# A change to a kernel

A Trainium2 kernel in Tile. Each change is traced through the code before it is run; then its result is given, and at the end why.

## The inputs

From the reference program:

~~~python
D_MODEL = 1024
BATCH = 1
SEQ = 1024
DEPTH = 1
M_HEADS = 4
M_V_DIM = 128
M_QK_DIM = 64
M_CHUNK = 64
A_HEADS = 8
A_HEAD_DIM = 64
WINDOWS = (128, 512, 2048)
DILATIONS = (1, 4, 16)
ROT_DIM = A_HEAD_DIM // 4
ROPE_THETA = 500000.0
MIX_WIDTH = M_HEADS * M_V_DIM + A_HEADS * A_HEAD_DIM
IN_SPLITS = (M_HEADS * M_QK_DIM, M_HEADS * M_QK_DIM, M_HEADS * M_V_DIM, M_HEADS * M_V_DIM,
             4 * M_HEADS, A_HEADS * A_HEAD_DIM, A_HEADS * A_HEAD_DIM, A_HEADS * A_HEAD_DIM)
IN_COLS = sum(IN_SPLITS)
D_FF = 2816
N_MOD = 9
HALF_STEP = 0.5
EPS = 1e-6
NEG_INF = -1e30
DEPTH_2 = 2
HEAD_DIM = 64
ATTN_W = D_MODEL // 2
N_Q_HEADS = ATTN_W // HEAD_DIM
N_KV_HEADS = N_Q_HEADS // 4
GQA_GROUP = N_Q_HEADS // N_KV_HEADS
KV_W = N_KV_HEADS * HEAD_DIM
CONV_W = D_MODEL // 4
CONV_HEADS = CONV_W // HEAD_DIM
CONV_K = 3
FFT_W = D_MODEL // 4
FFT_GROUP_DIM = 64
FFT_GROUPS = FFT_W // FFT_GROUP_DIM
MIX_W = ATTN_W + CONV_W + FFT_W
IN_W = sum(IN_SIZES)
GRID_W = 64
def setup_inputs(seed=0):
    out = dict(first_inputs(seed))
    for name, value in second_inputs(seed + 1).items():
        if name != "x":
            out[name + "_2"] = value
    return out
def setup_inputs(seed=0):
    import zlib
    import numpy as np
    out = dict(_drawn_inputs(seed))
    spreads = {}
    factors = {'g_ffn1': 8.0,
     'g_mix': 7.952,
     'g_q': 8.0,
     'g_k': 8.0,
     'g_mh': 51.436,
     'g_ffn2': 8.0,
     'g_final': 2.763,
     'b_ada_2': 8.0,
     'q_gain_2': 8.0,
     'k_gain_2': 8.0,
     'ln_b_2': 3.898}
    for name, (base, spread) in spreads.items():
        noise = np.random.default_rng([zlib.crc32(name.encode()), seed]).standard_normal(out[name].shape)
        drawn = base * np.exp(spread * noise) if base else spread * noise
        out[name] = __import__('jax').numpy.asarray(drawn.astype(out[name].dtype))
    for name, factor in factors.items():
        out[name] = (out[name] * factor).astype(out[name].dtype)
    return out
~~~

## The kernel

This version passes the check below. Parts that the changes do not touch are left out, as marked.

~~~python
import math
from contextlib import ExitStack
import numpy as np
import concourse.bass as bass
import concourse.tile as tile
from concourse import mybir
from concourse._compat import with_exitstack
F32 = mybir.dt.float32
F32R = mybir.dt.float32r
BF = mybir.dt.bfloat16
AF = mybir.ActivationFunctionType
OP = mybir.AluOpType
# ... lines 13 to 15 left out
P = 128
T = 1024
HT = 512
# ... lines 19 to 25 left out
NEG = -1.0e30
# ... lines 27 to 29 left out
HALVES = (slice(0, HT), slice(HT, T))
VEC = {}
def _vec_layout():
    at = 0
    for name, n in (("c", 8), ("b_ada", 72), ("g_ffn1", 8), ("g_mix", 8), ("g_ffn2", 8), ("g_final", 8),
                    ("g_mh", 4), ("g_q", 1), ("g_k", 1), ("gate_bias", 1), ("c_2", 8), ("b_ada_2", 48),
                    ("q_gain_2", 2), ("k_gain_2", 2), ("conv_w_2", 12), ("ln_g_2", 16), ("ln_b_2", 16)):
# ... lines 37 to 40 left out
class Pipe:
    def __init__(self):
        self.live, self.side = [], []
    def step(self):
        self.live = [g for g in self.live if next(g, self) is not self]
    def start(self, g):
        if next(g, self) is not self:
# ... lines 48 to 50 left out
    def go(self, g, parts=1):
        self.step()
        self.start(g)
        for i in range(parts):
# ... lines 55 to 104 left out
class Stream:
    def __init__(self, it, rate):
        self.it, self.rate, self.due, self.held = iter(it), rate, 0.0, None
    def feed(self, pipe):
        self.due = min(self.due + self.rate, 1 + self.rate)
        while self.due >= 1:
            g = self.held or next(self.it, None)
            self.held = None
            if g is None:
# ... lines 114 to 121 left out
    def items(self):
        if self.held:
            yield self.held
        yield from self.it
class Weights:
    def __init__(self, b, views, dve=False):
        self.b, self.views, self.dve = b, views, dve
        self.load = b.fetch_w
        self.stg, self.w = [], []
    def fetch(self, n):
        while len(self.stg) < min(n, len(self.views)):
            self.stg.append(self.load(*self.views[len(self.stg)]))
    def split(self, n):
        while len(self.w) < min(n, len(self.views)):
            self.fetch(len(self.w) + 1)
            i = len(self.w)
            self.w.append(self.b.split_w(self.stg[i], self.dve))
            self.stg[i] = None
    def begin(self, n=1):
        self.fetch(n + 2)
        self.split(n)
    def get(self, i, ahead=1):
        self.split(i + 1)
        if ahead:
            self.fetch(i + 3 + ahead)
            self.split(i + 1 + ahead)
        return self.w[i]
class Build:
    NU = 43
# ... lines 151 to 157 stand in the diff
        self.PS = ctx.enter_context(tc.tile_pool(name="pp", bufs=1, space=PSUM))
        self.D = ctx.enter_context(tc.tile_pool(name="dr", bufs=1, space=DRAM))
        self.epoch = None
        self.epoch_ins = []
        self.preload = None
        self.pipe = Pipe()
        self.ready = set()
    def U(self, dt=F32, shape=(P, T), name="u"):
        return self.S.tile(list(shape), dt, name=name, tag="u", bufs=self.NU)
    def pair(self, name="pair"):
        return self.U(F32R, (P, 2, HT), name)
    def half(self, dt=F32, name="hf"):
        return self.S.tile([P, HT], dt, name=name, tag="hf", bufs=self.NH)
    def small(self, shape, dt=F32, name="small", bufs=1):
        return self.S.tile(list(shape), dt, name=name, tag=name, bufs=bufs)
    def ps(self, shape=(P, HT), dt=F32):
        return self.PS.tile(list(shape), dt, name="ps", tag="ps", bufs=8)
    def dram(self, shape, name):
        return self.D.tile(list(shape), F32, name=name, tag=name, bufs=1)
    def use_set(self, name):
# ... lines 178 to 182 left out
        if self.preload is not None and not self.epoch_ins:
# ... lines 184 to 188 left out
    def act(self, out, in_, func, **kw):
        self.use_set(SILU if func == AF.Silu else EXPLOG)
        i = self.nc.scalar.activation(out, in_, func, **kw)
        self._after(i.ins, self.preload)
        self.epoch_ins.append(i.ins)
    def copy(self, out, in_, scale=1.0):
        self.nc.scalar.activation(out, in_, AF.Copy, scale=scale)
    def recip(self, out, in_):
        self.act(out, in_, AF.Ln)
        self.act(out, out, AF.Exp, scale=-1.0)
    def sigmoid(self, out, in_):
        self.act(out, in_, AF.Exp, scale=-1.0)
        self.act(out, out, AF.Ln, bias=1.0)
        self.act(out, out, AF.Exp, scale=-1.0)
    def rsqrt(self, out, in_, scale, eps_col):
        self.act(out, in_, AF.Ln, bias=self.eps[:, eps_col:eps_col + 1], scale=scale)
        self.act(out, out, AF.Exp, scale=-0.5)
    def split(self, src, hi, lo, dve=False):
        if dve:
            self.nc.vector.tensor_copy(hi, src)
        else:
            self.copy(hi, src)
        self.nc.vector.tensor_tensor(lo, src, hi.bitcast(F32), OP.subtract)
# ... lines 212 to 214 left out
    def load(self, dst, src):
        self.nc.sync.dma_start(dst.bitcast(F32) if dst.dtype == F32R else dst, src)
# ... lines 217 to 232 left out
    def split_w(self, s, dve=False):
        hi = self.U(F32R, s.shape, "wh")
        lo = self.U(F32R, s.shape, "wl")
        self.split(s, hi, lo, dve)
# ... lines 237 to 240 left out
    def gemm(self, ps, w, col, H, h, parts=1, ks=None):
        n = len(H)
        mm = self.nc.tensor.matmul
        for k in ks or range(n):
            wh, wl = (t[:, k, col:col + P] for t in w)
            rh, rl = H[k][h][:, 0], H[k][h][:, 1]
            mm(ps, wh, rh, start=k == 0, stop=False)
            mm(ps, wh, rl, start=False, stop=False)
            mm(ps, wl, rh, start=False, stop=k == n - 1)
            if k < n - 1 and (k + 1) * parts % n == 0:
                yield
    def new_h(self, n=NK):
        return [[None, None] for _ in range(n)]
    def whole(self, H, h):
        return lambda: (id(H), h) in self.ready
    def consts(self):
        nc, a = self.nc, self.a
        self.idr = self.small([P, P], F32R, name="ident")
        self.ident = self.idr.bitcast(F32)
        f = self.half(name="identf")
        nc.sync.dma_start(f[:, :P], a["c_ident"])
        nc.vector.tensor_copy(self.idr, f[:, :P])
        self.vec = self.small([P, NVEC], name="vec")
        nc.sync.dma_start(self.vec, a["vec"])
# ... lines 265 to 274 stand in the diff
        self.zeror = self.small([P, P], F32R, name="zeror")
        nc.vector.memset(self.zeror.bitcast(F32), 0.0)
        self.alt = self.small([P, 2], F32R, name="alt")
        alt = self.small([P, 2], name="altf")
        nc.sync.dma_start(alt, a["c_alt"])
        nc.vector.tensor_copy(self.alt, alt)
        self.mod = self.small([P, 72], name="mod")
        self.mod2 = self.small([P, 48], name="mod2")
        self.coef = self.small([P, 64], name="coef")
    def v(self, name, i=None):
        at, n = VEC[name]
        return self.vec[:, at:at + n] if i is None else self.vec[:, at + i:at + i + 1]
    def load_x(self, h):
        nc = self.nc
        x = self.a["x"].rearrange("o (t p) f -> p (o t) f", p=P)
        if h == 0:
            self.X = [self.U(name="x") for _ in range(NK)]
        xin, r = [self.U(name="xin") for _ in range(4)], self.small([P, 4], name="rx", bufs=2)
        for t in range(4):
            self.load(xin[t], x[:, 4 * h + t, :])
        yield
        sq, diag, rstd = self.U(name="sq"), self.half(name="diag"), self.half(name="rstd")
# ... lines 297 to 303 left out
        self.rsqrt(r, r, 1.0 / T, 0)
# ... lines 305 to 308 left out
        self.copy(rstd, self.total(diag))
        yield rstd
    def ada_start(self, w, c, bias, out, c0):
        mm = self.nc.tensor.matmul
        ts = []
        for q in range(4):
            ts.append(self.U(F32, (P, 2, 512), "adaw"))
            self.load(ts[q], w[c0 // HT][:, 2 * q:2 * q + 2])
        yield
        ps, f, row = self.ps(), c0 // P, self.half(name="adarow")
# ... lines 319 to 322 left out
        ps = self.ps()
        for j in range(4):
            mm(ps[:, 2 * j:2 * j + 2], row[0:1, j * P:(j + 1) * P], self.ones[0:1, 0:2], start=True, stop=True)
        self.nc.vector.tensor_tensor(out[:, f:f + 4], ps[:, 0:8:2], bias[:, f:f + 4], OP.add)
    def norm_start(self, X, r, a, s, H):
        ts = [self.half(name="xhat") for _ in range(NK)]
# ... lines 329 to 331 left out
        for i in range(2):
            for k in range(4 * i, 4 * i + 4):
                H[k][0] = p = self.pair("H")
                ak, sk = a[:, k:k + 1], s[:, k:k + 1]
                self.nc.scalar.activation(p[:, 0], ts[k], AF.Identity, bias=sk, scale=ak)
                t = self.half(name="t")
# ... lines 338 to 340 left out
    def ada(self, w, c, bias, out, c0, row=None, ahead=False, late=0):
        nc = self.nc
        def load(q):
            t = self.U(F32, (P, 2, 512), "adaw")
            self.load(t, w[c0 // HT][:, 2 * q:2 * q + 2])
            return t
# ... lines 347 to 349 left out
        acc = self.half(name="adacc")
# ... lines 351 to 360 left out
        if row is not None:
            b = self.half(name="brow")
            self.load(b[0:1], row[1])
            for _ in range(late):
                yield
            ps = self.total(acc)
            yield
            nc.vector.scalar_tensor_tensor(b[0:1], ps[0:1], 1.0, b[0:1], OP.add, OP.add)
            self.store(row[0], b[0:1])
            return
        for _ in range(late):
            yield
        ps = self.ps([P, 4, P])
        for j in range(4):
            nc.tensor.transpose(ps[:, j], acc[:, j * P:(j + 1) * P], self.ident)
        for _ in range(late):
            yield
        f = c0 // P
        nc.vector.tensor_reduce(out[:, f:f + 4], ps, AX.X, OP.add)
        nc.vector.tensor_tensor(out[:, f:f + 4], out[:, f:f + 4], bias[:, f:f + 4], OP.add)
    def add_sq(self, acc, x, first):
        if first:
            self.nc.scalar.activation(acc, x, AF.Square)
        else:
# ... lines 385 to 390 stand in the diff
        return ps
    def modulate(self, t, s, H, k, h):
        H[k][h] = p = self.pair("H")
        self.nc.scalar.activation(p[:, 0], t, AF.Identity, bias=s)
        self.nc.vector.scalar_tensor_tensor(p[:, 1], t, s, p[:, 0].bitcast(F32), OP.add, OP.subtract)
# ... lines 396 to 405 stand in the diff
            self.modulate(t, s[:, k:k + 1], H, k, h)
            if k in (1, 4):
                yield
        self.ready.add((id(H), h))
    def combine(self, H, B):
        nc = self.nc
        v = nc.vector.tensor_tensor
        for n in ("t1", "t2", "t3", "t4"):
            B[n] = [None] * 4
        for k in range(4):
            x = {}
            for n, i, h in (("11", k, 0), ("12", k, 1), ("22", 4 + k, 1), ("21", 4 + k, 0)):
                x[n] = self.half(name="hs")
                p = H[i][h].bitcast(F32)
                v(x[n], p[:, 0], p[:, 1], OP.add)
            yield
            yield
            t = {n: self.half(name="ht") for n in ("t1", "t2", "t3", "t4")}
            for n, a, b, op in (("t3", x["22"], x["12"], OP.subtract), ("t2", t["t3"], x["11"], OP.add),
# ... lines 425 to 427 left out
            for n in ("t2", "t1", "t3", "t4"):
                B[n][k] = p = self.pair("T")
                self.split(t[n], p[:, 0], p[:, 1])
# ... lines 431 to 439 left out
    def products(self, pairs, view, B, post, beside, ready):
# ... lines 441 to 450 left out
        def sums(n):
            for d, (name, a, b, op) in self.SUMS.items():
                if (n - d) % 7 == 0 and 0 <= (n - d) // 7 < len(pairs):
                    i = (n - d) // 7
                    Wr[i, name] = t = self.half(name="ws")
                    nc.gpsimd.tensor_tensor(t, Wr[i, a], Wr[i, b], op)
        def prep(n):
            sums(n)
            if 0 <= n < len(seq):
                i, j = seq[n]
                W[n] = p = self.pair("W")
                self.split(Wr[i, self.SEVEN[j][0]], p[:, 0], p[:, 1])
# ... lines 463 to 470 left out
        for n, (i, j) in enumerate(seq):
# ... lines 472 to 486 left out
            if j in (0, 2, 3):
                c = self.half(name="pc")
# ... lines 489 to 493 left out
            else:
                c = self.half(name="pq")
# ... lines 496 to 499 left out
    def ffn(self, H, X, XD, wgu, wdown, gate, fill, done, late, squares=True, begin=False):
# ... lines 501 to 514 left out
        wd.load = lambda i, grp: self.fetch_rows(wdown[i], grp)
        def gu(f, h, ahead=2, parts=1):
            pg, pu = self.ps(), self.ps()
            yield from self.gemm(pg, ws.get(order[f, 0], ahead), 0, H, h, parts)
            if parts > 1:
                yield
            yield from self.gemm(pu, ws.get(order[f, 1], ahead), 0, H, h, parts)
            yield
            yield from swiglu(f, h, pg, pu)
        def spill(f, h, e):
            p = self.pair("act")
            self.split(e, p[:, 0], p[:, 1])
# ... lines 527 to 530 left out
        def swiglu(f, h, pg, pu):
            e = self.half(name="e")
# ... lines 533 to 536 left out
        def gu_start(f):
            w, p = [ws.get(order[f, o], 2 if f == o == 0 else 1) for o in range(2)], [self.ps(), self.ps()]
            for ks in range(4), range(4, NK):
                for o in range(2):
                    yield from self.gemm(p[o], w[o], 0, H, 0, 1, ks)
                yield
            yield from swiglu(f, 0, *p)
        def post(f):
            g0 = yield
            self.act(g0, g0, AF.Silu)
            u1 = yield
            g1 = yield
            self.act(g1, g1, AF.Silu)
# ... lines 550 to 552 left out
            nc.vector.tensor_tensor(g0, g0, u0, OP.mult)
            nc.vector.tensor_tensor(g1, g1, u1, OP.mult)
            yield
            spill(f, 0, g0)
            yield
            spill(f, 1, g1)
# ... lines 559 to 563 left out
        def out(g, m, h, acc=None):
            A = [[act[f, 0], act[f, 1]] for f in groups[g]]
            ps = self.ps()
            yield from self.gemm(ps, wd.get(4 * g + m // 2), (m % 2) * P, A, h)
# ... lines 568 to 570 left out
            if acc is not None:
# ... lines 572 to 592 left out
        for f in range(n - 1):
            pipe.go(gu(f, 1, 0, 4), 8)
            if f == 0:
                pipe.start(sums)
                ws.split(2 * n)
# ... lines 598 to 602 left out
        def beside(i):
# ... lines 604 to 607 left out
            if i == 7 * len(rest) - 1:
                wd.split(1)
# ... lines 610 to 618 left out
                for h in range(2):
                    pipe.go(out(g, m, h))
                if g == 0:
                    load_x(m + 2)
                if m in (1, 5) and g:
                    fill()
                if m in (2, 4):
                    fetch_act(g + 1, (m - 2) // 2)
        pipe.step()
        pipe.step()
        yield
        for h in range(2):
            acc = self.half(name="acc") if squares else None
            for m in range(NK):
                pipe.go(out(G - 1, m, h, acc))
                if h and m == 0:
                    late()
            pipe.step()
            pipe.aside(done(h, acc))
# ... lines 638 to 656 stand in the diff
        nc.vector.tensor_tensor(q, q, sh, OP.add)
        yield
        p = self.pair("qk")
        self.split(q, p[:, 0], p[:, 1])
        self.spill_heads(D, m, h, p)
    def keep_post(self, ps, m, h, D):
        t = self.half(name="keep")
        self.copy(t, ps)
        yield
        self.store(D[m * P:(m + 1) * P, HALVES[h]], t)
    def mixer_proj(self, H):
        nc, a, pipe = self.nc, self.a, self.pipe
        D = self.dr = {}
        for n in ("aq", "ak"):
            D[n] = self.dram([8, P, T], n)
        for n in ("mq", "mk"):
            D[n] = self.dram([4, P, T], n)
        for n in ("mv", "mo", "av"):
            D[n] = self.dram([512, T], n)
# ... lines 676 to 680 left out
        ws = Weights(self, [(a["w_in"][s], NK, P) for _, _, s in tiles])
# ... lines 682 to 684 left out
        cos, sin = self.U(name="cos"), self.U(name="sin")
        gq = self.small([P, 1], name="gq1")
        shuf = [i ^ 8 for i in range(32)]
# ... lines 688 to 694 left out
        def item(i, h, ahead=1, parts=1):
            n, m, _ = tiles[i]
            ps = self.ps()
            yield from self.gemm(ps, ws.get(i, ahead), 0, H, h, parts)
            yield
            if n == "gate":
                nc.scalar.activation(z[:, HALVES[h]], ps, AF.Identity, bias=self.v("gate_bias"))
            elif n in ("mq", "mk"):
                yield from heads_post(ps, n, m, h)
            elif n in ("mv", "av"):
                yield from self.keep_post(ps, m, h, D[n])
            elif n == "mo":
                s = self.half(name="mo")
# ... lines 708 to 712 left out
            else:
                yield from self.qk_post(ps, m, h, gq if n == "aq" else self.v("g_k"), cos, sin, shuf, D[n])
# ... lines 715 to 729 left out
        def second():
            self.load(cos, a["c_cos1"])
            self.load(sin, a["c_sin1"])
            nc.vector.tensor_scalar(gq, self.v("g_q"), 0.125, None, OP.mult)
# ... lines 734 to 738 left out
    def gates(self, z):
# ... lines 740 to 743 left out
        self.act(L, L, AF.Exp, scale=-1.0)
        self.act(L, L, AF.Ln, bias=1.0)
# ... lines 746 to 761 left out
        self.ucol = self.small([P, 8, 8], name="ucol")
# ... lines 763 to 770 left out
        self.act(F, F, AF.Exp, scale=-1.0)
        D = self.dr
        for n, t in (("nM", M), ("gm", F)):
            D[n] = self.dram([8, T], n)
            for d in range(2):
                self.store(D[n][4 * d:4 * d + 4], t[64 * d:64 * d + 4])
    def mlstm_prep(self, heads):
        nc, D = self.nc, self.dr
        ld = self.load
        self.idd = self.small([P, P], F32R, name="idd")
# ... lines 781 to 784 left out
        def load(hd):
            Q1, Q2, K = (self.U(F32R, name=n) for n in ("mQ1", "mQ2", "mK"))
            nc.gpsimd.memset(Q2[64:128].bitcast(F32), 0.0)
            ld(K, D["mk"][hd])
            ld(Q1[0:64], D["mq"][hd, 0:64])
            ld(Q1[64:128], D["mq"][hd, 0:64])
            ld(Q2[0:64], D["mq"][hd, 64:128])
            vt = self.U(name="mvt")
            self.load(vt, D["mv"][hd * P:(hd + 1) * P])
            VH, VL = self.U(F32R, (P, 8, P), name="mVH"), self.U(F32R, (P, 8, P), name="mVL")
            heads[hd] = Q1, Q2, K, vt, VH, VL
            yield
        def values(hd, b):
            vt, VH, VL = heads[hd][3:]
            ps = self.ps([P, 4, P])
            for j in range(4):
                s = (4 * b + j) * P
                nc.tensor.transpose(ps[:, j], vt[:, s:s + P], self.ident)
            yield
            self.split(ps, VH[:, 4 * b:4 * b + 4], VL[:, 4 * b:4 * b + 4])
            if b:
                self.ready.add(("mlstm", hd))
        for hd in range(4):
            yield load(hd)
            for b in range(2):
                yield values(hd, b)
# ... lines 811 to 818 stand in the diff
            for d, c in ((0, HT - 1), (1, HT)):
                r = slice(4 * d, 4 * d + 4)
                self.load(cutn[:, r], D["nM"][r, c:c + 1].rearrange("r c -> c r").to_broadcast([P, 4]))
            for _ in range(4):
                yield
            nc.vector.tensor_scalar(cut, cutn, -1.0, None, OP.mult)
            for d in range(2):
                r = slice(4 * d, 4 * d + 4)
                for j in range(4):
                    nc.vector.tensor_tensor(kw[:, j, r], self.ucol[:, 4 * d + j, r], cutn[:, r], OP.add)
            self.act(kw, kw, AF.Exp)
        def maxima(hd, h, d, st):
            st["nM"], st["gm"] = self.half(name="nM"), self.half(name="gm")
            r = 4 * d + hd
            for t, n in ((st["nM"], "nM"), (st["gm"], "gm")):
                self.load(t, D[n][r:r + 1, HALVES[h]].to_broadcast([P, HT]))
        def add(st, t, cs):
            if "sum" not in st:
                st["sum"] = t
            else:
                nc.gpsimd.tensor_tensor(st["sum"][:, cs], st["sum"][:, cs], t[:, cs], OP.add)
        def state(hd, h, d, st):
            Q1, Q2, K, _, VH, VL = heads[hd]
# ... lines 842 to 846 left out
            ks, kp = self.half(name="mks"), self.pair("mkp")
            for j in range(4):
                nc.scalar.activation(ks[:, j * P:(j + 1) * P], pk[:, j], AF.Copy, scale=kw[:, j, r:r + 1])
            self.split(ks, kp[:, 0], kp[:, 1])
# ... lines 851 to 860 left out
            mm(ps[:, 1], ks[:, 0:P], self.ones, start=True, stop=True)
            yield
            C = self.half(F32R, name="mC")
# ... lines 864 to 867 left out
            w = self.half(name="mw")
            self.act(w, st["nM"], AF.Exp, bias=cut[:, r:r + 1])
            yield
            yield
            p2 = [self.ps(), self.ps()]
            for i in range(2):
                for q in (Q1, Q2):
                    mm(p2[i], C[:, i * P:(i + 1) * P], q[:, HALVES[h]], start=q is Q1, stop=q is Q2)
            yield
            den, st["num"] = self.half(name="mden"), w
            nc.vector.scalar_tensor_tensor(den, p2[1], 1.0 / P, w, OP.mult, OP.mult)
            nc.vector.tensor_tensor(w, p2[0], w, OP.mult)
            add(st, den, slice(0, HT))
        def block(hd, h, d, j, order, st):
            Q1, Q2, K, _, VH, VL = heads[hd]
            nM = st["nM"]
            E = self.half(name="mE")
            jh = j - 4 * h
            c0, c1 = (jh * P, HT) if d == 0 else (0, (jh + 1) * P)
            ps = self.ps()
            sl, tl, cs = slice(j * P, (j + 1) * P), slice(h * HT + c0, h * HT + c1), slice(c0, c1)
            mm(ps[:, cs], K[:, sl], Q1[:, tl], start=True, stop=False)
# ... lines 890 to 901 stand in the diff
            p = self.pair("mS")
            self.copy(p[:, 0, cs], E[:, cs])
            yield
            self.lows(p[:, 1, cs], E[:, cs], p[:, 0, cs])
            add(st, E, cs)
            yield
            yield
            if first:
                st["acc"] = self.ps()
            n_ = st["acc"][:, cs]
            mm(n_, VH[:, j], p[:, 0, cs], start=first, stop=False)
            mm(n_, VL[:, j], p[:, 0, cs], start=False, stop=False)
            mm(n_, VH[:, j], p[:, 1, cs], start=False, stop=last)
            if not last:
                return
            if h != d:
                while "num" not in st:
                    yield
                yield
            d_ = self.total(st["sum"])
            yield
            ad, g = self.half(name="mad"), st["gm"]
# ... lines 924 to 931 left out
                nc.vector.tensor_tensor(x, st["acc"], x, OP.add)
# ... lines 933 to 939 left out
            s = self.half(name="msig")
# ... lines 941 to 943 left out
            ps = self.total(sq)
            yield
            r = sq
            self.rsqrt(r, ps, 1.0 / P, 0)
# ... lines 948 to 952 left out
            self.split(x, p[:, 0], p[:, 1])
# ... lines 954 to 993 left out
    WIN = [min(max(P * i - 64, 0), T - 256) for i in range(8)]
# ... lines 995 to 999 left out
    def cls(r, c):
        return slice(r + 512 * c, min(T, r + 512 * (c + 1)), 4)
    def attn1_prep(self, heads):
        nc, D = self.nc, self.dr
# ... lines 1004 to 1006 left out
        def load(hd):
            Q1, K1 = self.U(F32R, name="aQ1"), self.U(F32R, name="aK1")
            ld(Q1, D["aq"][hd])
            ld(K1[0:64], D["ak"][hd, 0:64])
            ld(K1[64:128], D["ak"][hd, 0:64])
            scores[hd] = Q1, K1, self.small([P, 16], name="amc", bufs=4)
            yield
        def load2(hd):
            Q1, K1, _ = scores[hd]
# ... lines 1016 to 1020 left out
            for t, i in ((Q2, 0), (mt, 8)):
                v = maxd[hd][i:i + 8].rearrange("(o a) b -> o (a b)", o=1)
                self.load(t[64:128], v.to_broadcast([64, T]))
            vl = self.U(F32R, (P, 2, 8, 64), name="aVl")
            heads[hd] = Q1, Q2, K1, K2, self.VN[hd % 2], self.VC[hd % 2], vl, vt
            for _ in range(5):
# ... lines 1027 to 1031 left out
        def values(hd, b):
# ... lines 1033 to 1038 left out
            self.split(ps, (vn, vc)[b][:, :, 0:64], vl[:, b])
# ... lines 1040 to 1058 left out
        def rows(hd):
# ... lines 1060 to 1063 left out
            r = self.small([16, P], F32R, name="mrow", bufs=2)
# ... lines 1065 to 1096 left out
    def attn1(self, YD, Y, heads, beside):
# ... lines 1098 to 1102 left out
        def classes(hd, c, st):
            Q1, Q2, K1, K2, vn, vc, vl = heads[hd][:7]
            E, Eh = exps()
            for b in range(2):
# ... lines 1107 to 1112 left out
                self.act(E[:, 2 * b:2 * b + 2], ps, AF.Exp)
            yield
            self.copy(Eh, E)
            yield
            El = self.U(F32R, (P, 4, 256), name="aEl")
            self.lows(El, E, Eh, pool=True)
            yield
            if c == 0:
                st["acc"] = [self.ps([P, 2, 256]) for _ in range(2)]
# ... lines 1122 to 1134 left out
        def band(hd, q, st):
            Q1, Q2, K1, K2, vn, vc, vl = heads[hd][:7]
            E, Eh = exps()
            for b in range(2):
# ... lines 1139 to 1145 left out
                self.act(E[:, 2 * b:2 * b + 2], ps, AF.Exp)
            yield
            self.copy(Eh, E)
            yield
            El = self.U(F32R, (P, 4, 256), name="aEl")
            self.lows(El, E, Eh, pool=True)
            yield
            if q == 0:
                st["acc2"] = acc = [self.ps() for _ in range(2)]
# ... lines 1155 to 1188 left out
            for h in range(2):
                p = self.pair("ay")
                self.split(yt[:, HALVES[h]], p[:, 0], p[:, 1])
# ... lines 1192 to 1204 left out
        yield from beside
    def w_out_head(self, w, gate, XD, YD):
        ws = Weights(self, [(w[i][:, 0:4], 4, 256) for _ in range(2) for i in range(4)])
        Y = [[None, None] for _ in range(4)]
        def loads(h):
# ... lines 1210 to 1212 left out
            for _ in range(3):
                yield
            self.ready.add(("ym", h))
        def item(m, h):
            ps = self.ps()
            yield from self.gemm(ps, ws.get(4 * h + m // 2), (m % 2) * P, Y, h)
            x = self.half(name="xh")
# ... lines 1220 to 1237 left out
    def w_out(self, Y, YD, w, gate, X, XD, done, late):
        pipe = self.pipe
        ws = Weights(self, [(w[i][:, 4:8], 4, 256) for i in range(4)])
        accs = [self.half(name="acc") for _ in range(2)]
        def load(h):
            for k in range(3):
                Y[k][h] = self.pair("y")
                self.load(Y[k][h], YD[4 + k, h].rearrange("s p n -> p s n"))
            yield
        def item(m, h):
            ps = self.ps()
            yield from self.gemm(ps, ws.get(m // 2), (m % 2) * P, Y, h, 1, range(3))
            if h == 0 and m < n:
                yield
            yield from self.gemm(ps, ws.get(m // 2), (m % 2) * P, Y, h, 1, range(3, 4))
# ... lines 1253 to 1277 left out
        pipe.until(lambda: Y[3][1] is not None)
# ... lines 1279 to 1285 left out
    def row(self, src, name):
        t = self.U(name=name)
        self.load(t, src.to_broadcast([P, T]))
        return t
    def moments(self, x):
        nc = self.nc
        b, mv = self.small([P, 2, 6], name="bn", bufs=2), self.small([P, 3], name="mv", bufs=4)
# ... lines 1293 to 1296 left out
    def standard(self, x, out):
        mv = self.moments(x)
        yield
        self.rsqrt(mv[:, 2:3], mv[:, 1:2], 1.0, 1)
        yield
        self.nc.vector.tensor_scalar(out, x, mv[:, 0:1], mv[:, 2:3], OP.subtract, OP.mult)
    def to_features(self, us, a, s, H, h):
        nc = self.nc
        def item(k):
# ... lines 1306 to 1309 left out
            t = self.half(name="ht")
            H[k][h] = p = self.pair("H")
            ps = ps.rearrange("p a b -> p (a b)")
            nc.scalar.activation(t, ps, AF.Identity, bias=s[:, k:k + 1], scale=a[:, k:k + 1])
# ... lines 1314 to 1320 left out
    def from_ffn(self, X, g, XT, a, s, H, h):
        nc = self.nc
        us = {}
        def item(t):
            ps = [self.ps([P, 4, P]) for _ in range(2)]
# ... lines 1326 to 1328 left out
            x, r = self.U(name="xt"), self.small([P, 3], name="rms", bufs=2)
# ... lines 1330 to 1334 left out
            self.rsqrt(r[:, 2:3], r[:, 2:3], 1.0 / T, 0)
# ... lines 1336 to 1340 left out
            yield from self.standard(x, u)
# ... lines 1342 to 1345 left out
        yield from self.to_features(us, a, s, H, h)
    def layer(self, l, H, XT, late, nxt=None):
        nc, a, pipe = self.nc, self.a, self.pipe
        mm = nc.tensor.matmul
        D = self.dr = {}
        D["q"], D["k"] = self.dram([8, P, T], f"q_{l}"), self.dram([2, P, T], f"k_{l}")
        D["v"], D["ga"] = self.dram([P, T], f"v_{l}"), self.dram([512, T], f"ga_{l}")
# ... lines 1353 to 1364 left out
        ws.begin()
        yield
        cos, sin = self.U(name="cos"), self.U(name="sin")
        self.load(cos, a["c_cos2"])
        self.load(sin, a["c_sin2"])
        gq = self.small([P, 1], name="gq2", bufs=2)
        nc.vector.tensor_scalar(gq, self.v("q_gain_2", l), 0.125, None, OP.mult)
        shuf = [i ^ 16 for i in range(32)]
        fu = [self.U(name="fu") for _ in range(2)]
        G = [self.U(name="fgate") for _ in range(2)]
        conv = {}
        def silu(ps, out):
            s = self.half(name="sil")
            self.sigmoid(s, ps)
            nc.vector.tensor_tensor(out, s, ps, OP.mult)
        def item(i, h, ahead=1, parts=1):
            n, m = (early + rest)[i]
            hs = HALVES[h]
            ps = self.ps()
# ... lines 1384 to 1392 stand in the diff
                self.copy(fu[m][:, hs], ps)
            elif n == "gf":
                silu(ps, G[m][:, hs])
            elif n == "ga":
                s = self.half(name="ga")
                silu(ps, s)
                yield
                self.store(D["ga"][m * P:(m + 1) * P, hs], s)
            elif n == "cu":
                if h == 0:
                    conv[m] = self.U(name="cp"), self.U(name="co")
                self.copy(conv[m][1][:, hs], ps)
            elif n == "cc":
                p, o = conv[m]
                nc.vector.tensor_tensor(p[:, hs], ps, o[:, hs], OP.mult)
                if h:
                    yield
                    w = [self.v("conv_w_2", 6 * l + 2 * j + m) for j in range(3)]
                    nc.vector.tensor_scalar(o, p, w[1], None, OP.mult)
                    nc.vector.scalar_tensor_tensor(o[:, 1:], p[:, :T - 1], w[0], o[:, 1:], OP.mult, OP.add)
                    nc.vector.scalar_tensor_tensor(o[:, :T - 1], p[:, 1:], w[2], o[:, :T - 1], OP.mult, OP.add)
# ... lines 1414 to 1418 left out
            else:
                o = conv[m][1][:, hs]
                s = self.half(name="gc")
# ... lines 1422 to 1425 left out
                self.split(o, p[:, 0], p[:, 1])
# ... lines 1427 to 1441 left out
        prep.rate = self.R4
# ... lines 1443 to 1448 left out
        def ahead(j):
# ... lines 1450 to 1452 left out
            wso.split(j - 1)
        us = [{}, {}]
        def tokens(t, early=False):
# ... lines 1456 to 1467 left out
            def residual(c):
                hs = HALVES[c]
                nc.vector.tensor_tensor(z[:, hs], ps[c], g1[:, hs], OP.mult)
# ... lines 1471 to 1492 left out
            self.rsqrt(mv[:, 2:3], mv[:, 1:2], 1.0, 1)
# ... lines 1494 to 1496 left out
            for hs in HALVES:
                nc.vector.scalar_tensor_tensor(z[:, hs], z[:, hs], mv[:, 2:3], lb[:, hs], OP.mult, OP.add)
                if nxt is None:
                    self.store(a["out"][0, rows, hs], z[:, hs])
            if nxt is None:
                return
            self.store(nxt[0][rows], z)
            yield from self.standard(z, z)
            us[h][t % 4] = z
        def features():
            for h in range(2):
                yield lambda: len(us[h]) == 4
                yield from self.to_features([us[h][t] for t in range(4)], nxt[1], nxt[2], nxt[3], h)
        if nxt is not None:
            pipe.aside(features(), 2)
        def beside(i):
            for _ in range(2):
# ... lines 1514 to 1517 left out
        g1 = self.row(self.g1[l], "g1")
        lg, lb = self.row(a["ln_g_2"][l:l + 1], "lng"), self.row(a["ln_b_2"][l:l + 1], "lnb")
        pipe.until(lambda: Y[3][1] is not None)
# ... lines 1521 to 1533 left out
    def fourier(self, l, fu, G, YD):
# ... lines 1535 to 1538 left out
        def mats(i):
            fm = self.half(name="fm")
# ... lines 1541 to 1547 left out
            F[i] = f = self.half(F32R, name="fmh")
# ... lines 1549 to 1551 left out
        def groups(i, e):
            u = fu[i]
            d = self.half(name="fd")
# ... lines 1555 to 1557 left out
            self.split(d, p[:, 0], p[:, 1])
            yield
            AB[i, e] = ah, al = self.U(F32R, (P, 4, 256), name="fah"), self.U(F32R, (P, 4, 256), name="fal")
            for jj in range(2):
# ... lines 1562 to 1569 left out
                self.split(ps, ah[:, 2 * jj:2 * jj + 2], al[:, 2 * jj:2 * jj + 2])
            self.ready.add((l, "AB", i, e))
        def tokens(e, m, i):
            if m == i == 0:
                O[e] = [[self.ps(), self.ps()] for _ in range(2)]
# ... lines 1575 to 1581 left out
            if e == m == 0:
                for j in range(4):
                    for t in (ah, al):
                        mm(ps[:, 256:258], t[:, j, sl], self.alt, start=False, stop=j == 3 and t is al)
# ... lines 1586 to 1589 left out
            t = self.half(name="ft")
# ... lines 1591 to 1602 left out
        def store(i):
            yield
            for h in range(2):
                p = self.pair("fy")
                self.split(G[i][:, HALVES[h]], p[:, 0], p[:, 1])
# ... lines 1608 to 1619 left out
    def attn2_prep(self, l, heads):
        nc, D = self.nc, self.dr
# ... lines 1622 to 1624 left out
        def load_kv(kv):
# ... lines 1626 to 1642 left out
            self.split(ps, vh[:, :, 0:64], vl[:, :, 0:64])
        def load(hd):
            Q1 = self.U(F32R, name="bQ1")
            ld(Q1, D["q"][hd])
            scores[hd] = Q1, KV[hd // 4], self.small([P, 24], name="bmc", bufs=3)
            yield
        def maxima(hd, i):
            Q1, (K1, _, _, _), mc = scores[hd]
            pss = [self.ps() for _ in range(2)]
# ... lines 1652 to 1656 left out
        def rows(hd):
# ... lines 1658 to 1664 left out
            r = self.small([16, P], F32R, name="mrow", bufs=2)
            self.copy(r[0:8], ps[0:8])
            maxd[hd] = self.dram([8, P], f"max2_{l}_{hd}")
            self.store(maxd[hd], r[0:8])
        def load2(hd):
            Q1, kv, _ = scores[hd]
            Q2 = self.U(F32R, name="bQ2")
            ld(Q2[0:64], D["q"][hd, 0:64])
            ld(Q2[64:128], maxd[hd].rearrange("(o a) b -> o (a b)", o=1).to_broadcast([64, T]))
# ... lines 1674 to 1686 left out
        yield from begin(0)
        for hd in range(9):
            if hd < 7:
                yield from begin(hd + 1)
# ... lines 1691 to 1698 left out
    def attn2(self, l, Y, heads, late, beside):
        nc, D = self.nc, self.dr
        mm = nc.tensor.matmul
        def block(hd, j, st):
            Q1, Q2, K1, K2, vh, vl = heads[hd]
            ks = slice(j * P, (j + 1) * P)
            E, Eh = self.U(name="bE"), self.U(F32R, name="bEh")
            for h in range(2):
# ... lines 1707 to 1709 left out
                self.act(E[:, HALVES[h]], ps, AF.Exp)
            yield
            self.copy(Eh, E)
            yield
            El = self.U(F32R, name="bEl")
            self.lows(El, E, Eh)
            yield
            if j == 0:
                st["acc"] = [self.ps(), self.ps()]
# ... lines 1719 to 1734 left out
            self.act(R[0:64], R[0:64], AF.Exp, scale=-1.0)
# ... lines 1736 to 1743 left out
            for h in range(2):
                Y[hd // 2][h] = p = self.pair("by")
                self.split(yt[:, HALVES[h]], p[:, 0], p[:, 1])
# ... lines 1747 to 1760 left out
    def run(self):
        nc, a, pipe = self.nc, self.a, self.pipe
        self.consts()
        cs = self.small([P, 8], name="cs")
        self.sigmoid(cs, self.v("c"))
        nc.vector.tensor_tensor(cs, cs, self.v("c"), OP.mult)
        mod, mod2, coef = self.mod, self.mod2, self.coef
        wa = a["w_ada"]
        def ada1(c0):
            return self.ada(wa, cs, self.v("b_ada"), mod, c0, ahead=c0 < 2048, late=2 * (c0 >= 2048))
        def ada2(l, c0):
            row = (self.g1[l][:, c0 - 2048:c0 - 1536], a["b_ada_2"][l:l + 1, c0:c0 + 512]) if c0 >= 2048 else None
            return self.ada(a["w_ada_2"][l], self.v("c_2"), self.v("b_ada_2")[:, 24 * l:24 * l + 24],
                            mod2[:, 24 * l:24 * l + 24], c0, row, late=2)
# ... lines 1775 to 1779 left out
        self.g1 = [self.dram([1, T], f"g1{l}") for l in range(2)]
# ... lines 1781 to 1783 left out
        starts = [self.ada_start(wa, cs, self.v("b_ada"), mod, c0) for c0 in (1024, 0)]
# ... lines 1785 to 1798 left out
        XD = self.dram([T, T], "xspill")
# ... lines 1800 to 1812 left out
        starts2 = [ada1(c0) for c0 in (1536, 512)]
# ... lines 1814 to 1821 left out
        for _ in range(2):
            next(loads[1])
        for g in starts2:
            for _ in g:
# ... lines 1826 to 1834 left out
        for _ in ffn:
# ... lines 1836 to 1845 left out
        prep, rest = self.mlstm_prep(heads), Stream(second(), self.R1)
        for _ in range(3):
# ... lines 1848 to 1850 left out
        prep1 = Stream(self.attn1_prep(heads1), self.R5)
# ... lines 1852 to 1858 left out
        XT = [self.dram([T, T], f"xres{l}") for l in range(2)]
        c1 = [self.small([P, 8], name=f"c1{l}") for l in range(2)]
        H4, H5 = self.new_h(), self.new_h()
        def to_layer(h, acc):
            if h == 0:
                self.gf = self.row(a["g_final"], "gfin")
            yield from self.from_ffn(X, self.gf, XT[0], c1[0], mod2[:, 0:8], H4, h)
        layer1 = self.layer(1, H5, XT[1], lambda: None)
        layer0 = self.layer(0, H4, XT[0], lambda: next(layer1), (XT[1], c1[1], mod2[:, 24:32], H5))
# ... lines 1868 to 1871 left out
        head = Stream(head, self.R3)
        pipe.weave(self.mlstm(YD, heads), Stream(prep, 0.18), rest, prep1, attn, head, drain=False)
        prep1.rate = self.R2
        rest.rate = self.R6
        pipe.weave(attn.items(), rest, prep1, head)
        for _ in out:
# ... lines 1878 to 1883 left out
        for l in range(2):
            nc.vector.tensor_scalar(c1[l], mod2[:, 24 * l + 8:24 * l + 16], 1.0, None, OP.add)
        for _ in ffn:
# ... lines 1887 to 1890 left out
        for _ in layer0:
# ... lines 1892 to 1895 left out
        for _ in layer1:
# ... lines 1897 to 1905 left out
def tables():
    f = np.float32
    out = {}
    pos = np.arange(T, dtype=f)
    d = np.arange(P) % 64
    inv = (500000.0 ** (-2.0 * np.arange(8) / 16)).astype(f)
    ang = (pos[None, :] * inv[d % 8][:, None]).astype(np.float64)
    rot = (d < 16)[:, None]
    out["c_cos1"] = np.where(rot, np.cos(ang), 1.0).astype(f)
    out["c_sin1"] = np.where(rot, np.where((d < 8)[:, None], -np.sin(ang), np.sin(ang)), 0.0).astype(f)
    inv = (f(1.0) / (10000.0 ** (np.arange(0, 32, 2) / 32)).astype(f)).astype(f)
    row, col = np.floor(np.arange(T) / 64).astype(f), (np.arange(T) % 64).astype(f)
    p2 = np.where((d < 32)[:, None], row[None, :], col[None, :]).astype(f)
    ang = (p2 * inv[d % 16][:, None]).astype(f).astype(np.float64)
    out["c_cos2"] = np.cos(ang).astype(f)
    out["c_sin2"] = np.where((d % 32 < 16)[:, None], -np.sin(ang), np.sin(ang)).astype(f)
    n = np.arange(64)
    w = 2 * np.pi * ((n[:, None] * n[None, :]) % 64) / 64
    z = np.zeros((64, 64))
    bd = lambda m: np.block([[m, z], [z, m]])
    out["c_dft64"] = np.concatenate([bd(np.cos(w)), bd(np.sin(w))], axis=1).astype(f)
    n = np.arange(512)
    dft = np.zeros((2, 2, 512, 256))
    for e in range(2):
        w = 2 * np.pi * ((n[:, None] * (2 * n[None, :256] + e)) % T) / T
# ... lines 1931 to 1938 stand in the diff
    n = near.astype(int) + (x % 4 == 0)
    out["c_cadd"] = np.array([NEG, LOG1, LOG2])[n].astype(f)
    return out
def layouts(i):
    out = {}
    f = np.float32
    def cols(v):
        v = np.asarray(v).reshape(-1)
        return np.ascontiguousarray(v.reshape(-1, P).T)
    gb = np.zeros((P, 1), f)
    for g in range(4):
        gb[32 * g:32 * g + 4, 0] = np.asarray(i["gate_bias"])[0, g]
    two = lambda v: np.tile(np.asarray(v).reshape(-1, 64), (1, 2)).T
    parts = dict(c=cols(i["c"]), b_ada=cols(i["b_ada"]), g_ffn1=cols(i["g_ffn1"]), g_mix=cols(i["g_mix"]),
                 g_ffn2=cols(i["g_ffn2"]), g_final=cols(i["g_final"]), g_mh=cols(i["g_mh"]),
                 g_q=two(i["g_q"]), g_k=two(i["g_k"]), gate_bias=gb, c_2=cols(i["c_2"]),
                 b_ada_2=cols(i["b_ada_2"]), q_gain_2=two(i["q_gain_2"]), k_gain_2=two(i["k_gain_2"]),
                 conv_w_2=cols(i["conv_w_2"]), ln_g_2=cols(i["ln_g_2"]), ln_b_2=cols(i["ln_b_2"]))
    out["vec"] = np.ascontiguousarray(np.concatenate([parts[n] for n in VEC], axis=1))
    out["c_ident"] = np.eye(P, dtype=f)
    wi = np.asarray(i["w_in"])[0]
    wg = np.zeros((T, P), f)
    for g in range(4):
        wg[:, 32 * g:32 * g + 4] = wi[:, 1536 + 4 * g:1540 + 4 * g]
    out["w_in"] = slabs(np.concatenate([wi[:, :1536], wg, wi[:, 1552:]], axis=1), P)
    for n, c in (("w_ada", HT), ("w_gu1", P), ("w_gu2", P), ("w_down1", 256), ("w_down2", 256), ("w_out", 256)):
        out[n] = slabs(np.asarray(i[n])[0], c)
    for n, c in (("w_ada_2", HT), ("w_in_2", P), ("w_out_2", HT)):
        out[n] = np.stack([slabs(w, c) for w in np.asarray(i[n])])
# ... lines 1968 to 1978 left out
def kernel(**inputs):
    import concourse.bacc as bacc
    from concourse.bass_utils import run_bass_kernel_spmd
# ... lines 1982 to 1986 left out
    a["out"] = nc.dram_tensor("out_0", (1, T, T), F32, kind="ExternalOutput").ap()
# ... lines 1988 to 1991 left out
~~~

## The check

Each version is built for the chip and then run in the instruction-level simulator with its race detector on. The run must end, and the outputs must be finite and agree with the reference within bounds. A version can fail by a data race, a semaphore race, a deadlock, NaN or inf, wrong values, a read of memory that it has not written, or a refusal by the build. The simulator fills memory that was never written with NaN and refuses most reads of bytes that still belong to an earlier tile. Tile gives a tile its slot at its first write; tiles of one tag take their slots in the order in which the code first writes them, while other ready work may be reordered; a deadlock over slots is found when the kernel is built.

## Change 1, to the kernel above

~~~diff
--- before.py
+++ after.py
@@ -151,7 +151,7 @@
     NH = 14
     NA = 4
     NE = 6
-    R1, R2, R3, R4, R5, R6 = 0.5, 2.6, 0.5, 1.3, 0.4, 1.0
+    R1, R2, R3, R4, R5, R6 = 0.45, 2.6, 0.5, 1.3, 0.6, 1.0
     def __init__(self, ctx, tc, a, taps=None, stop=None):
         self.tc, self.nc, self.a, self.taps, self.stop = tc, tc.nc, a, taps or {}, stop
         self.S = ctx.enter_context(tc.tile_pool(name="sb", bufs=1))
@@ -265,10 +265,11 @@
         self.onesr = self.small([P, P], F32R, name="ones")
         self.ones = self.onesr.bitcast(F32)
         nc.vector.memset(self.ones, 1.0)
-        self.bd = self.small([P, P], name="bd")
-        nc.vector.memset(self.bd, 0.0)
-        nc.vector.memset(self.bd[0:64, 0:64], 1.0)
-        nc.vector.memset(self.bd[64:128, 64:128], 1.0)
+        self.bd = self.small([P, P], F32R, name="bd")
+        bd = self.bd.bitcast(F32)
+        nc.vector.memset(bd, 0.0)
+        nc.vector.memset(bd[0:64, 0:64], 1.0)
+        nc.vector.memset(bd[64:128, 64:128], 1.0)
         self.eps = self.small([P, 2], name="eps")
         nc.vector.memset(self.eps[:, 0:1], EPS)
         nc.vector.memset(self.eps[:, 1:2], LN_EPS)
@@ -385,6 +386,15 @@
             sq = self.half(name="sq")
             self.nc.scalar.activation(sq, x, AF.Square)
             self.nc.vector.tensor_tensor(acc, acc, sq, OP.add)
+    def parts(self, x):
+        p = [self.half(F32R, name="sp") for _ in range(2)]
+        self.split(x, *p)
+        return p
+    def total2(self, p, ones):
+        ps = self.ps()
+        for i in range(2):
+            self.nc.tensor.matmul(ps, ones, p[i], start=i == 0, stop=i == 1)
+        return ps
     def total(self, acc):
         ps = self.ps()
         self.nc.tensor.matmul(ps, self.ones, acc, start=True, stop=True)
@@ -396,10 +406,12 @@
     def norm_mod(self, X, a, s, H, h, acc, r=None):
         nc = self.nc
         yield
+        if r is None:
+            p = self.parts(acc)
         yield
         if r is None:
             r = self.half(name="rstd")
-            self.rsqrt(r, self.total(acc), 1.0 / T, 0)
+            self.rsqrt(r, self.total2(p, self.onesr), 1.0 / T, 0)
         for k in range(NK):
             t = self.half(name="nrm")
             nc.vector.scalar_tensor_tensor(t, X[k][:, HALVES[h]], a[:, k:k + 1], r, OP.mult, OP.mult)
@@ -638,19 +650,24 @@
     def spill_heads(self, D, m, h, p):
         for e in range(2):
             self.store(D[2 * m + e].rearrange("(s p) n -> p s n", s=2)[:, :, HALVES[h]], p[64 * e:64 * e + 64])
-    def qk_post(self, ps, m, h, gain, cos, sin, shuf, D):
+    def qk_post(self, ps, m, h, gain, cos, sin, shuf, D, parts=False):
         nc = self.nc
-        q, r, sh = self.half(name="q"), self.half(name="r"), self.half(name="sh")
+        q, r = self.half(name="q"), self.half(name="r")
         self.copy(q, ps)
         nc.scalar.activation(r, ps, AF.Square)
-        yield
-        yield
-        pm = self.ps()
-        nc.tensor.matmul(pm, self.bd, r, start=True, stop=True)
+        p = self.parts(r) if parts else None
+        yield
+        yield
+        if parts:
+            pm = self.total2(p, self.bd)
+        else:
+            pm = self.ps()
+            nc.tensor.matmul(pm, self.bd.bitcast(F32), r, start=True, stop=True)
         yield
         self.rsqrt(r, pm, 1.0 / 64, 0)
         nc.vector.scalar_tensor_tensor(q, q, gain, r, OP.mult, OP.mult)
         yield
+        sh = self.half(name="sh")
         nc.vector.stream_shuffle(sh, q, shuf)
         nc.vector.tensor_tensor(q, q, cos[:, HALVES[h]], OP.mult)
         nc.vector.tensor_tensor(sh, sh, sin[:, HALVES[h]], OP.mult)
@@ -811,8 +828,6 @@
     def mlstm(self, YD, heads):
         nc, D = self.nc, self.dr
         mm = nc.tensor.matmul
-        tri = self.small([P, 2, P], name="tri")
-        self.load(tri, self.a["c_tri"])
         cut, cutn = (self.small([P, 8], name=n) for n in ("mcut", "mcutn"))
         kw = self.small([P, 4, 8], name="mkw")
         def weights():
@@ -890,12 +905,9 @@
             mm(ps[:, cs], K[:, sl], Q2[:, tl], start=False, stop=True)
             u = self.ucol[:, j, 4 * d + hd:4 * d + hd + 1]
             g0, g1 = jh * P, (jh + 1) * P
-            r0, r1 = (g1, c1) if d == 0 else (c0, g0)
-            g = E[:, g0:g1]
-            nc.vector.scalar_tensor_tensor(g, nM[:, g0:g1], u, tri[:, d], OP.add, OP.add)
-            self.act(g, g, AF.Exp)
-            if r1 > r0:
-                self.act(E[:, r0:r1], nM[:, r0:r1], AF.Exp, bias=u)
+            self.act(E[:, cs], nM[:, cs], AF.Exp, bias=u)
+            g, sign = E[:, g0:g1], 1 - 2 * d
+            nc.gpsimd.affine_select(g, g, [[sign, P]], OP.is_ge, 0.0, base=0, channel_multiplier=-sign)
             yield
             first, last = j == order[0], j == order[-1]
             nc.vector.tensor_tensor(E[:, cs], E[:, cs], ps[:, cs], OP.mult)
@@ -1384,9 +1396,9 @@
             yield from self.gemm(ps, ws.get(i, ahead), 0, H, h, parts)
             yield
             if n == "q":
-                yield from self.qk_post(ps, m, h, gq, cos, sin, shuf, D["q"])
+                yield from self.qk_post(ps, m, h, gq, cos, sin, shuf, D["q"], True)
             elif n == "k":
-                yield from self.qk_post(ps, m, h, self.v("k_gain_2", l), cos, sin, shuf, D["k"])
+                yield from self.qk_post(ps, m, h, self.v("k_gain_2", l), cos, sin, shuf, D["k"], True)
             elif n == "v":
                 yield from self.keep_post(ps, 0, h, D["v"])
             elif n == "fu":
@@ -1931,8 +1943,6 @@
         dft[e, 0], dft[e, 1] = np.cos(w), -np.sin(w)
     out["c_dft"] = np.stack([[slabs(m, 256)[0] for m in e] for e in dft.astype(f)])
     out["c_alt"] = np.tile(np.where(np.arange(P) % 2, -1.0, 1.0).astype(f)[:, None], (1, 2))
-    x = np.arange(P)[None, :] - np.arange(P)[:, None]
-    out["c_tri"] = np.stack([np.where(x < 0, NEG, 0.0), np.where(x > 0, NEG, 0.0)], axis=1).astype(f)
     x = np.arange(384)[None, :] - P - np.arange(P)[:, None]
     near = np.abs(x) <= 64
     out["c_badd"] = np.where(near, LOG1, NEG).astype(f)
~~~

### Trace

1. The hunks, in order.
- Rates: R1 goes 0.5 to 0.45 and R5 goes 0.4 to 0.6 (how often streams are fed).
- `bd` becomes an F32R tile, memset through a bitcast.
- New `parts` (two "hf" halves) and `total2` (one PS tile, two matmuls).
- `norm_mod` splits `acc` one step earlier and sums the two parts.
- `qk_post` gains an option `parts`, and `sh` is created later.
- `mlstm` drops the `tri` tile and its load.
- `block` replaces add-mask-then-Exp by Exp over all of `cs` followed by `nc.gpsimd.affine_select`.
- Layer q and k pass `True`.
- `c_tri` leaves the tables.

2. Rates. `feed` adds `rate` to `due` and caps it at `1 + rate`; the same generators come in the same order. Only the interleaving changes: 0.6 starts an attn1_prep item in about three of five feeds, against two of five before. Buffers could be stretched, but consumers that need another stream's tiles use `ready` sets. No printed line shows a cycle here.

3. `bd`. Three memsets write all [128,128]: zero, then two 64x64 blocks of ones. Does the F32 path still read the right bytes? `self.bd.bitcast(F32)` with F32 `r` keeps both operands F32, and `total2(p, self.bd)` has both F32R. The values 0 and 1 survive any rounding. `zeror` is initialised the same way in printed code. The tile's size is unchanged.

4. `parts`. `self.split(x, *p)` copies `x` into `p[0]` on ScalarE, then VectorE writes `x - hi` into `p[1]`, reading `hi.bitcast(F32)`. Both are [128,512] F32R, and each is written whole before it is read. In `total2` the output is [128,512] F32, 2048 bytes: one bank, as the Trainium skill on PSUM requires. The flags are `start` at i=0 and `stop` at i=1 with the two matmuls adjacent, so the group adds hi and lo correctly. `r` is overwritten by `rsqrt` only after the split reads it, and Tile orders that.

5. `norm_mod`: could `parts(acc)` be traced before the last `add_sq` into `acc`? In `ffn`, `pipe.go(out(G - 1, m, h, acc))` starts m=7. `gemm` with parts=1 never yields, since (k+1) % n == 0 only at k = n-1. Then comes `pipe.step()`, then `pipe.aside(done(h, acc))`. The split comes after the first yield of `norm_mod`, and older generators are stepped first. Lines inside `out` are left out (568 to 570), so the exact margin cannot be counted. One step of slack is lost, and no printed line shows it was needed.

6. `parts` with `r` given: `p` is unset, but `total2(p, ...)` is under the same `r is None`, so it is never read unset.

7. Halves in `qk_post`, tag "hf", 14 slots. Per item: `q`, `r` and two `sp` are written in the first stage; `sp` dies at `total2` two yields later; `r` dies after the product; `sh` comes in last. With one item entered per step, the stages hold 4, 4, 2, 1, and the oldest adds `sh`: about 12 at the peak, against about 8 before. Does it exceed 14? Other users in the layer hold halves too (among them `s` of silu, `keep`, `ht`). Moving the `sh = self.half(...)` line does not itself change the slot time, since a slot is given at the first write. The order `early + rest` is left out, so the sum with neighbours cannot be formed. Twelve fits; the margin is two.

8. PS tiles: both branches take one PS tile per item, as before. No growth.

9. Removal of `tri`: 2*128*4 = 1024 bytes per partition are freed. Its only printed reader was the removed `scalar_tensor_tensor`. `r0`, `r1` were used only in the removed lines.

10. New block mask. E partitions are s, columns are t. For d=0, sign=1: the value is t - p, kept where it is >= 0, which matches the old `x < 0` masked. For d=1, sign=-1: the value is p - t, kept where t <= p, which matches `x > 0` masked. Trips: h=0, j=0, d=0 gives g0=0, g1=128, cs 0 to 512; j=3 gives cs 384 to 512, equal to g; j=7, h=1, jh=3 likewise. For d=1, j=4, h=1: jh=0, cs 0 to 128. Every column of g lies inside `cs`, so the in-place select reads written bytes.

11. Engine legality: E is an SBUF half, and GpSimd is barred from PSUM. Its predecessor is the ScalarE Exp and its successors are the VectorE multiply and the splits; all touch E, so Tile places the waits. GpSimd also runs `add` on E, after the multiply. A [128,128] select stays in each core's own partitions.

12. Can Exp overflow in the masked corner? There u_s + nM_t has s outside the running maximum, so it is not bounded by 0, where the old mask of -1e30 came first. With strongly closed forget gates, 127 steps could pass 88 and give inf. The select then fills 0.0 in place of the value instead of multiplying by zero, so no inf*0 is formed before `E * ps`. Gate magnitudes sit in left-out lines (740 to 770) and in weights not printed. An inf would exist only transiently in E.

13. Layer calls: both pass `True`, so the fp32 branch remains for the first mixer only.

14. Weighing. No certain fault was found. Possible ones are a transient inf that a strict finiteness check would catch, a slot cycle on "hf", and a late `add_sq`. The riskiest new access is the unbounded Exp, closed by `affine_select(..., OP.is_ge, 0.0, ...)` running before the multiply. The forecast leans to passing.

Verdict before the run: it passes the check (chance of passing: 63 in 100).

### Result

The version produced NaN or inf.

~~~text
NonfiniteError: dt.float32@nM_6478_set:[[512, 128], [1, 512]]_acted has 2449 nonfinite elements, 3.73687744140625%
~~~

## Trying a fix

Step 12 found it. nM_6478_set names the Exp's input: [[512, 128], [1, 512]] is all of `nM[:, cs]` when `cs` spans a half. Its 2449 elements fit in the 8128 masked ones. Masking must precede Exp; selecting `nM` with `NEG` does so without `tri`.

~~~diff
--- before.py
+++ after.py
@@ -906,7 +906,10 @@
             u = self.ucol[:, j, 4 * d + hd:4 * d + hd + 1]
             g0, g1 = jh * P, (jh + 1) * P
-            self.act(E[:, cs], nM[:, cs], AF.Exp, bias=u)
+            r0, r1 = (g1, c1) if d == 0 else (c0, g0)
             g, sign = E[:, g0:g1], 1 - 2 * d
-            nc.gpsimd.affine_select(g, g, [[sign, P]], OP.is_ge, 0.0, base=0, channel_multiplier=-sign)
+            nc.gpsimd.affine_select(g, nM[:, g0:g1], [[sign, P]], OP.is_ge, NEG, base=0, channel_multiplier=-sign)
+            self.act(g, g, AF.Exp, bias=u)
+            if r1 > r0:
+                self.act(E[:, r0:r1], nM[:, r0:r1], AF.Exp, bias=u)
             yield
             first, last = j == order[0], j == order[-1]
~~~

The masked corner now enters Exp near -1e30 and leaves as zero; the kept corner and the remaining columns get the same sums as the passing kernel. No tile is added, but the first write of E moves to GpSimd, which could alter slot waits. The earlier run stopped inside `mlstm`, so the split sums of the two later layers are still untested. Their group flags and halves look sound, so a pass is likely. Chance of passing: 85 in 100.

The patched version passed the check.

The run confirms that masking `nM` before Exp cures the fault, and that GpSimd as first writer of `E` and the later layers' split sums pass; the patched version was not run on a chip. `tri` and `c_tri` stay removed; the single Exp per block is given up for up to two. "Masking must precede Exp" is too strong: capping the sum before Exp and selecting afterwards would also bound it.

## Why change 1 failed

The check fails a version by NaN or inf, and the message shows that an activation's own result counts, not only an output. Before the change, `scalar_tensor_tensor(..., tri[:, d], OP.add, OP.add)` added -1e30 ahead of Exp, and the plain Exp covered only `r0:r1`.

On a chip (not run) the select with fill 0.0 would likely remove the inf before the multiply by `ps`; harm there is not settled.

The trace in hindsight. Step 12 asked the right question. Its sentence "An inf would exist only transiently in E." holds, but it is no defence: the check lists "NaN or inf" as a failure of its own, beside wrong values, and the select comes after the Exp has written its result. The gate lines that set the size of the exponent are left out; that it overflowed is shown by the message.

Step 14 is the false step: it called the Exp the riskiest access and let `affine_select` close it, while the same step listed "a transient inf that a strict finiteness check would catch".

The other suspicions, the "hf" slots and the split of `acc` one step earlier, stand in the patched version too and did not fail there.

To carry over. When a mask moves from before an Exp to after it, bound the exponent over the elements the mask used to cover; if nothing holds it below about 88, the Exp itself can write inf, and a check that looks at intermediates fails there whatever is selected later.
